# A change to a kernel

A Trainium2 kernel in raw Bass. Each change is traced through the code before it is run; then its result is given, and at the end why.

## The inputs

From the reference program:

~~~python
D_MODEL = 1024
BATCH = 1
SEQ = 256
DEPTH = 1
HEAD_DIM = 64
DSA_GROUPS = ((128, 1), (512, 4), (2048, 16))
DSA_HEADS_PER_GROUP = 4
DSA_HEADS = DSA_HEADS_PER_GROUP * len(DSA_GROUPS)
MOBA_HEADS = 8
MOBA_BLOCK = 256
MOBA_TOPK = 3
MOBA_Q_CHUNK = 64
D_FF = ((8 * D_MODEL // 3 + 127) // 128) * 128
DSA_WIDTH = DSA_HEADS * HEAD_DIM
MOBA_WIDTH = MOBA_HEADS * HEAD_DIM
DSA_OUT = DSA_HEADS_PER_GROUP * HEAD_DIM
IN_WIDTH = 3 * DSA_WIDTH + 3 * MOBA_WIDTH + 2 * D_MODEL
EPS = 1e-6
NEG = -1e30
f32 = jnp.float32
DEPTH_2 = 2
N_Q_A = 16
N_KV_A = 2
GROUP_A = N_Q_A // N_KV_A
WINDOW = 128
BLOCK = 128
N_H_B = 16
ROT_DIM = HEAD_DIM // 4
ROPE_THETA = 500000.0
D_FF_2 = -(-8 * D_MODEL // (3 * 256)) * 256
N_MIXERS = 2
N_A = (DEPTH_2 + 1) // 2
N_B = DEPTH_2 // 2
QKV_A = (N_Q_A + 2 * N_KV_A) * HEAD_DIM
QKV_B = 3 * N_H_B * HEAD_DIM
_drawn_inputs = setup_inputs
def setup_inputs(seed=0):
    out = dict(first_inputs(seed))
    for name, value in second_inputs(seed + 1).items():
        if name != "x":
            out[name + "_2"] = value
    return out
def setup_inputs(seed=0):
    import zlib
    import numpy as np
    out = dict(_drawn_inputs(seed))
    spreads = {}
    factors = {'norm_ffn1': 5.695,
     'norm_mix': 6.612,
     'norm_ffn2': 7.26,
     'norm_final': 2.768,
     'ada_b_2': 3.764,
     'norm1_g_2': 4.204,
     'q_norm_a_2': 8.0,
     'k_norm_a_2': 8.0,
     'sinks_a_2': 32.297,
     'norm2_g_2': 6.08}
    for name, (base, spread) in spreads.items():
        noise = np.random.default_rng([zlib.crc32(name.encode()), seed]).standard_normal(out[name].shape)
        drawn = base * np.exp(spread * noise) if base else spread * noise
        out[name] = __import__('jax').numpy.asarray(drawn.astype(out[name].dtype))
    for name, factor in factors.items():
        out[name] = (out[name] * factor).astype(out[name].dtype)
    return out
~~~

## The kernel

This version passes the check below. Parts that the changes do not touch are left out, as marked.

~~~python
from contextlib import ExitStack
import numpy as np
import concourse.bass as bass
from concourse import mybir
P = 128
S = 256
D = 1024
KD = D // P
FF = 2816
KF = FF // P
HD = 64
EPS = 1e-6
CH = 8
CW = CH * P
RAW = 6
RING = 7
HS = S + 64
FAR = 1e33
NEG = -1e30
ALU = mybir.AluOpType
ACT = mybir.ActivationFunctionType
F32 = mybir.dt.float32
F32R = mybir.dt.float32r
EXP_LN_SET = 6
# ... lines 25 to 31 stand in the diff
HEADS_A = 12
HEADS_B = 8
SLOPE_A = [2.0 ** (-8.0 * (h + 1) / HEADS_A) for h in range(HEADS_A)]
SLOPE_B = [2.0 ** (-8.0 * (h + 1) / HEADS_B) for h in range(HEADS_B)]
def by_output(outs, K, group, late):
    head, rest = outs[:group], outs[group:]
    order = [(o, k) for o in head for k in range(K - late)]
    order += [(o, k) for k in range(K - late, K) for o in head]
    return order + [(o, k) for o in rest for k in range(K)]
def in_groups(outs, *groups):
    order, a = [], 0
    for n in groups:
        order += [(o, k) for k in range(KD) for o in outs[a:a + n]]
        a += n
    return order + [(o, k) for o in outs[a:] for k in range(KD)]
def ffn_order(n):
    outs = [(f"{w}{n}", f) for f in range(KF) for w in ("gate", "up")]
    return in_groups(outs, 4, 4, 4) if n > 1 else in_groups(outs, 4)
def down_order(n):
    return by_output([(f"down{n}", m) for m in range(KD)], KF, 4, 2)
MIX1_OUTS = ([("ka", i) for i in range(6)] + [("va", i) for i in (0, 2, 4)] + [("qa", i) for i in (0, 2, 4, 1, 3, 5)]
             + [("kb", 0), ("vb", 0), ("qb", 0), ("kb", 1), ("qb", 1), ("kb", 2), ("vb", 2), ("qb", 2), ("kb", 3), ("qb", 3)]
             + [(w, i) for i in range(KD) for w in ("ga", "gb")])
def mix1_order():
    order = by_output(MIX1_OUTS[:6], KD, 3, KD)
    for w, i in MIX1_OUTS[6:]:
        pair = (0, 1) if w[0] == "v" else (0,)
        order += [((w, i + n), k) for k in range(KD) for n in pair]
    return order
def up_order():
    return [o for m in range(KD) for o in by_output([("upa", m)], 2, 0, 0) + by_output([("upb", m)], 4, 0, 0)]
MIX2_OUTS = [("k2", 0), ("v2", 0)] + [("q2", i) for i in range(KD)]
MIX3_OUTS = [(w, i) for i in range(KD) for w in ("k3", "v3", "q3")]
def heads_order(name):
    groups = (0, 1, 2, 3), (4, 5), (6, 7)
    order = [((name, m), k) for ks in (range(0, 3), range(3, LATE)) for group in groups for k in ks for m in group]
    return order + [((name, m), k) for m in range(KD) for k in range(LATE, KD)]
STAGES = (("ffn0", ffn_order(0)), ("down0", down_order(0)), ("mix1", mix1_order()), ("up", up_order()),
          ("wout", by_output([("wout", m) for m in range(KD)], KD, 4, KD)),
          ("ffn1", ffn_order(1)), ("down1", down_order(1)), ("mix2", in_groups(MIX2_OUTS, 3)), ("wo2", heads_order("wo2")),
          ("ffn2", ffn_order(2)), ("down2", down_order(2)), ("mix3", in_groups(MIX3_OUTS, 3)), ("wo3", heads_order("wo3")),
# ... lines 73 to 79 stand in the diff
    assert _n % CH == 0
    _n += len(_order)
LAST = {o: i for i, (o, k) in enumerate(TILES)}
FIRST = {o: i for i, (o, k) in reversed(list(enumerate(TILES)))}
PAIRED = ("va", "vb")
MARKS, END, CHUNK_END = set(), {}, []
for _o, _i in LAST.items():
    MARKS.add(_i + 1 if _o[0] in PAIRED and _o[1] % 2 == 0 else _i)
MARKS |= set(range(CH - 1, len(TILES), CH))
_rank = {i: n + 1 for n, i in enumerate(sorted(MARKS))}
for _o, _i in LAST.items():
    END[_o] = _rank[_i + 1 if _o[0] in PAIRED and _o[1] % 2 == 0 else _i]
CHUNK_END = [_rank[c * CH + CH - 1] for c in range(NW)]
NA = 2 * 6 * KD
def stream_order():
    seq, n = [], 0
    for c in range(NW):
        seq.append(("w", c))
        due = sum(share * min(max(c - a, 0), b - a) / (b - a) for a, b, share in ADA_SPANS)
        while n < min(NA, int(due + 1e-6)):
            seq.append(("a", n))
            n += 1
    assert n == NA
    return seq
SEQ = stream_order()
AT = {x: s for s, x in enumerate(SEQ)}
VEC = {}
for _name, _n in (("g_ffn1", 8), ("g_mix", 8), ("g_ffn2", 8), ("g_fin", 8), ("n1", 16), ("n2", 16), ("adab", 96),
                  ("gq", 1), ("gqp", 1), ("gk", 1), ("gkp", 1), ("sink", 16)):
    VEC[_name] = (sum(n for _, n in VEC.values()), _n)
NVEC = sum(n for _, n in VEC.values())
CON = {}
for _name, _n in (("ident", P), ("ones", P), ("perm", P), ("tri", P), ("dmask", 3 * P), ("mask2", S), ("blk", 2),
                  ("invf", 1), ("dist", 4 * S)):
    CON[_name] = (sum(n for _, n in CON.values()), _n)
# ... lines 115 to 142 left out
def part_count(c):
    return c + 1 + HALVED
# ... lines 145 to 150 left out
SQUARES = [2 if s == 3 else 1 for s in range(7)]
# ... lines 152 to 184 left out
assert all(c % RING == (RING - 1 if o > 0 else 0) and -16 <= o <= 16 for c, o in NUDGED.items())
# ... lines 186 to 188 left out
def two_blocks(nc: bass.Bass, x_in, stream, ada, con_in, c_in, pos_in, out):
    with ExitStack() as ctx:
# ... lines 191 to 197 left out
        wlo = sb("wlo", [P, RING * CW + 32], F32R)
# ... lines 199 to 203 left out
        hhi = sb("hhi", [P, KD, HS], F32R)
# ... lines 205 to 220 left out
        ps = ctx.enter_context(nc.psum_tensor("ps", [P, 8, 512], F32))
# ... lines 222 to 281 left out
        first_in = [sem(f"first_in{i}") for i in range(2 * HALVED)]
        x_part = [sem(f"x_part{i}") for i in range(len(X_PARTS) - 1)]
        cond_in, pos_in_sem, con_all, stored = (sem(n) for n in ("cond_in", "pos_in", "con_all", "stored"))
        hi_done, lo_done, gemm, ada_done = (sem(n) for n in ("hi_done", "lo_done", "gemm", "ada_done"))
# ... lines 286 to 304 left out
        def ring(w, c, a=0, b=CW):
            o = c % RING * CW + 16 + NUDGED.get(c, 0)
            return w[:, o + a:o + b]
# ... lines 308 to 332 left out
            return mod[:, layer, o + m:o + m + 1]
        def res_bank(r, m):
            if r in (0, 1):
                return (4 + m) % 8, 0
            if r in (2, 4, 6):
                return m, 0
            return (((5, 0, 1, 2) if r == 3 else (0, 1, 2, 3))[m // 2], m % 2 * S)
        def gu_pair(n, f):
            return 2 * ((FFN_OFF[n] + f) % 4)
        def scaled_no(n, f):
            return (n * KF if n < 2 else 2 * KF + RAW_F * (n - 2)) + f + 1
        def rs_area(s):
            if s == 0:
                return ps[:, 0, S:2 * S]
            return ps[:, 2 * ((FFN_OFF[s // 2] + 3) % 4) + 1 if s % 2 == 0 else 7, :]
        def mix1_bank(o):
            n = MIX1_OUTS.index(o)
            return n if n < 6 else (n - 6) % 3
        def mix2_bank(o):
            return (0, 1, 5, 3, 4, 6, 0, 1, 5, 0)[MIX2_OUTS.index(o)]
        def mix3_bank(o):
            n = MIX3_OUTS.index(o)
            return (5, 6)[n - 3] if n in (3, 4) else n % 3
        def tokens(tt):
            return slice(P * tt, P + 2 * P * tt)
        block = ctx.enter_context(nc.Block())
        @block.sync
        def _(e):
            def load_x(i):
                a, b = (NVEC + X_PARTS[i] * S if i else 0), NVEC + X_PARTS[i + 1] * S
                e.dma_start(vx[:, a:b], x_in[:, a:b]).then_inc(x_part[i], 16)
            load_x(0)
            for s, (kind, n) in enumerate(SEQ):
                slot = s % RAW
                if s < HALVED:
# ... lines 368 to 375 stand in the diff
                        if kind0 == "w":
                            e.wait_ge(lo_done, part_count(n0))
# ... lines 378 to 385 stand in the diff
                    e.dma_start(con[:], con_in).then_inc(con_all, 16)
                    e.dma_start(pos[:], pos_in).then_inc(pos_in_sem, 16)
            for m in range(KD):
                e.wait_ge(x_new, 6 * KD + m + 1)
                e.dma_start(out[m * P:(m + 1) * P, :], x[:, m, :]).then_inc(stored, 16)
            e.wait_ge(stored, 16 * KD)
        def landed(e, s):
            slot = s % RAW
            e.wait_ge(raw_in[slot], 16 * (s // RAW + (slot >= HALVED)))
        @block.tensor
        def _(e):
            at = [0]
            def tiles(upto, begin, operand):
                while at[0] < upto:
                    i = at[0]
                    o, kt = TILES[i]
                    c, j = divmod(i, CH)
                    bank = begin(o, i == FIRST[o])
                    r_hi, r_lo = operand(o, kt)
                    if j == 0:
                        e.wait_ge(hi_done, part_count(c))
                    if o[0] in PAIRED:
                        wh, wl = (ring(w, c, j * P, (j + 2) * P) for w in (whi, wlo))
                        for tt in range(2):
                            b, x_hi, x_lo = bank[:, tt * S:tt * S + S], r_hi[:, tt * P:tt * P + P], r_lo[:, tt * P:tt * P + P]
                            e.matmul(b, x_hi, wh, start=kt == 0 and tt == 0, stop=False, skip_group_check=True)
                            if j == 0 and tt == 0:
                                e.wait_ge(lo_done, part_count(c))
                            e.matmul(b, x_hi, wl, start=False, stop=False, skip_group_check=True)
                            mm = e.matmul(b, x_lo, wh, start=False, stop=kt == KD - 1, skip_group_check=True)
                        at[0] = i + 2
                    else:
                        wh, wl = (ring(w, c, j * P, (j + 1) * P) for w in (whi, wlo))
                        shared = o[0] in ("wo2", "wo3") and o[1] % 2 == 1
                        e.matmul(bank, wh, r_hi, start=i == FIRST[o] and not shared, stop=False, skip_group_check=True)
                        e.matmul(bank, wh, r_lo, start=False, stop=False, skip_group_check=True)
                        if j == 0:
                            e.wait_ge(lo_done, part_count(c))
                        mm = e.matmul(bank, wl, r_hi, start=False, stop=i == LAST[o], skip_group_check=True)
                        at[0] = i + 1
                    if at[0] - 1 in MARKS:
                        mm.then_inc(gemm, 1)
            def normed(s, n, anew=False):
                seen = set()
                def operand(o, kt):
# ... lines 431 to 435 left out
                            e.wait_ge(sh_lo, s - 2)
                    return hhi[:, kt, 0:n], hlo[:, kt, 0:n]
                return operand
            def sums(s):
                n, bank = SQUARES[s], rs_area(s)
                if s in PARTED:
                    if s == 0:
                        e.wait_ge(onesr_ok, 1)
                    e.wait_ge(sr_hi, part_no(s))
                    e.matmul(bank[:, 0:S], onesr[:], sr[:, 0, :], start=True, stop=False, skip_group_check=True)
                    e.wait_ge(sr_lo, part_no(s))
                    e.matmul(bank[:, 0:S], onesr[:], sr[:, 1, :], start=False, stop=True, skip_group_check=True).then_inc(rs_sum, 1)
                else:
                    e.wait_ge(ss_done, sum_no(s, KD - 1, n - 1))
                    for i in range(n):
                        mm = e.matmul(bank[:, i * S:(i + 1) * S], k("ones"), ss[i][:], start=True, stop=True, skip_group_check=True)
                    mm.then_inc(rs_sum, 1)
            def root_columns():
                e.wait_ge(rb_done, 2)
                for tt in range(2):
                    mm = e.matmul(ps[:, 7, tt:tt + 1], Rb[:, tt * P:(tt + 1) * P], k("ident", 0, 1), start=True, stop=True, skip_group_check=True)
                mm.then_inc(rt_sum, 1)
                e.wait_ge(rt_sum, 1)
            def first_chunks():
                outs = [o for o, kt in TILES[:4]]
                for kt in range(2 * HALVED):
                    e.wait_ge(h_hi, row_no(0, kt))
                    e.wait_ge(h_lo, row_no(0, kt))
                    e.wait_ge(hi_done, kt + 1)
                    banks = [ps[:, gu_pair(0, f) + (w[0] == "u"), 0:S] for w, f in outs]
                    c, j = divmod(4 * kt, CH)
                    for i, bank in enumerate(banks):
                        wh = ring(whi, c, (j + i) * P, (j + i + 1) * P)
                        e.matmul(bank, wh, hhi[:, kt, 0:S], start=kt == 0, stop=False, skip_group_check=True)
                        e.matmul(bank, wh, hlo[:, kt, 0:S], start=False, stop=False, skip_group_check=True)
                    e.wait_ge(lo_done, kt + 1)
                    for i, bank in enumerate(banks):
                        mm = e.matmul(bank, ring(wlo, c, (j + i) * P, (j + i + 1) * P), hhi[:, kt, 0:S], start=False, stop=False, skip_group_check=True)
                    if kt % 2:
                        mm.then_inc(gemm, 1)
                at[0] = HALVED * CH
            def ffn(n):
                s, c0 = FFN_S[n], C0[f"ffn{n}"] * CH
                def begin(o, new):
                    w, f = o
                    up = w[0] == "u"
                    if new:
                        if f >= 4 and not up:
                            if n < 2 or f < RAW_F + 4:
                                e.wait_ge(gu_scaled, scaled_no(n, f - 4))
                            else:
                                e.wait_ge(hid_f, n * KF + f - 3)
                        if f == 3 and up and n:
                            e.wait_ge(rb_done, s + 1)
                        if n == 2 and f == 0 and up:
                            e.wait_ge(x_new, (s - 1) * KD + 2)
                    return ps[:, gu_pair(n, f) + up, 0:S + 2 if f < RAW_F and n > 1 or f == COLS_F and n == 0 else S]
                operand = normed(s, S + 2 if n > 1 else S)
                if n == 0:
                    first_chunks()
                    tiles(COLS_AT, begin, operand)
                    e.wait_ge(cols_ok, 1)
                    rows = operand
                    def operand(o, kt):
                        rows(o, kt)
                        return (hhi[:, kt, 0:S + 2], hlo[:, kt, 0:S + 2]) if o[1] == COLS_F else rows(o, kt)
                tiles(c0 + SUM_AT[s], begin, operand)
                sums(s)
                if n > 1:
                    tiles(c0 + 8 * CH, begin, operand)
                    operand = normed(s, S, True)
                tiles(c0 + 44 * CH, begin, operand)
            def down(n):
                c0 = C0[f"down{n}"] * CH
                r = RES.index(f"down{n}")
                seen = set()
                def begin(o, new):
# ... lines 513 to 525 left out
                tiles(c0 + 22 * CH, begin, operand)
            def turn(dst, src, n):
                for j in range(n):
                    mm = e.transpose(dst[:, j * P:(j + 1) * P], src(j), k("ident"))
                return mm
            def times_values(pT, value, first, last):
                bank = ps[:, 7, :]
                for tt, cols in enumerate((slice(0, S), slice(P, S))):
                    for hh in range(2):
                        mm = e.matmul(bank[HD * hh:HD * hh + HD, cols], value(tt, hh), pT(hh)[:, S * tt:S + P * tt],
                                      start=first and tt == 0, stop=last and tt == 1, skip_group_check=True)
                return mm
            def mix1():
                c0 = C0["mix1"] * CH
                operand = normed(1, S)
                def begin(o, new):
# ... lines 542 to 550 left out
                    bank = mix1_bank(MIX1_OUTS[n])
                    return ps[:, bank, :] if o[0] in PAIRED else ps[:, bank, 0:S]
                def upto(tick, tile=0):
                    tiles(c0 + tick * CH + tile, begin, operand)
                def scores(u):
# ... lines 556 to 560 left out
                    for part in range(2):
                        for hh in range(2):
                            half = slice(HD * hh, HD * hh + HD)
                            mm = e.matmul(ps[:, 3 + hh, P * part:P + 2 * P * part], q1[half, i, P * part:P * part + P], k1[half, i, 0:P + P * part],
                                          start=True, stop=True, skip_group_check=True)
                    mm.then_inc(s1_done, 1)
                def keys_first(u):
# ... lines 568 to 571 left out
                    for hh in range(2):
                        for j in range(3):
                            mm = e.transpose(ps[:, 6 - hh, j * P:(j + 1) * P], sA[:, hh, g % 2 if jp is None else g, j * P:(j + 1) * P], k("ident"))
                    mm.then_inc(t1_done, 1)
# ... lines 576 to 597 left out
            def up():
# ... lines 599 to 612 left out
                tiles((C0["up"] + 6) * CH, begin, operand)
            def wout():
# ... lines 615 to 626 left out
                tiles((C0["wout"] + 8) * CH, begin, operand)
# ... lines 628 to 642 left out
            def mix2():
                c0 = C0["mix2"] * CH
# ... lines 645 to 660 left out
                def upto(tick, tile=0):
                    tiles(c0 + min(tick * CH + tile, 10 * CH), begin, operand)
                    if tick >= 10:
                        tiles(c0 + tick * CH + tile, *products)
                def turn_queries(n, w1, w2):
# ... lines 666 to 670 left out
                    bank = ps[:, 2, :]
                    e.matmul(bank[:, 0:S], k("perm"), w1, start=True, stop=True, skip_group_check=True)
                    for tt in range(2):
                        mm = e.matmul(bank[:, S + 2 * tt:S + 2 * tt + 2], w2[:, tt * P:(tt + 1) * P], k("blk"), start=True, stop=True,
                                      skip_group_check=True)
                    mm.then_inc(x2_done, 1)
                def key_roots():
                    e.wait_ge(dgk_ok, 1)
                    e.wait_ge(du2, 2)
                    for hh in range(2):
                        mm = e.matmul(ps[HD * hh:HD * hh + HD, 2, 0:S], k("ones", 0, HD), dgk[:, hh, :], start=True, stop=True,
                                      skip_group_check=True)
                    mm.then_inc(kb2_done, 1)
                def scores(i):
# ... lines 685 to 690 left out
                    for part in range(2):
                        for hh in range(2):
                            half = slice(HD * hh, HD * hh + HD)
                            mm = e.matmul(ps[:, 3 + hh, P * part:P + 2 * P * part], q2[half, i, P * part:P * part + P], kT2[half, 0:P + P * part],
                                          start=True, stop=True, skip_group_check=True)
                    mm.then_inc(s2_done, 1)
                def keys_first(i):
# ... lines 698 to 704 left out
                    for j in range(6):
                        dst = ps[:, 6, j * P:(j + 1) * P] if j < 4 else ps[:, 7, (j - 2) * P:(j - 1) * P]
                        o = (1, 2 + P, 2 + 2 * P)[j % 3]
                        mm = e.transpose(dst, s2[:, i % 4, j // 3, o:o + P], k("ident"))
                    mm.then_inc(t2_done, 1)
# ... lines 710 to 741 left out
            def mix3():
                c0 = C0["mix3"] * CH
# ... lines 744 to 758 left out
                def upto(tick, tile=0):
                    tiles(c0 + min(tick * CH + tile, 24 * CH), begin, operand)
                    if tick >= 24:
                        tiles(c0 + tick * CH + tile, *products)
                def turn_values(i):
# ... lines 764 to 767 left out
                    for j in range(2):
                        mm = e.transpose(ps[:, 3 + j, 3 * P:4 * P], vt3[:, i % 2, 1, j * P:(j + 1) * P], k("ident"))
                    mm.then_inc(vT3_done, 1)
                def scores(i):
# ... lines 772 to 775 left out
                    for part in range(2):
                        for hh in range(2):
                            half = slice(HD * hh, HD * hh + HD)
                            mm = e.matmul(ps[:, 3 + hh, S * part:S + P * part], k3[half, b, 1, P * part:P * part + P], q3[half, b, 1, P * part:S],
                                          start=True, stop=True, skip_group_check=True)
                    mm.then_inc(z3_done, 1)
                def behind(i):
                    for hh in range(2):
# ... lines 784 to 790 left out
                        for part in range(2):
                            e.matmul(c[:, 0:3 * P], trir[:, 0, :], zr3[:, n, part, :], start=part == 0, stop=False, skip_group_check=True)
                        for part in range(2):
                            mm = e.matmul(c[:, P:S], trir[:, 1, :], zr3[:, n, part, S:3 * P], start=False, stop=part == 1, skip_group_check=True)
                        mm.then_inc(c3_done, 1)
# ... lines 796 to 819 left out
            for _ in range(WARM):
                mm = e.matmul(ps[:, 7, 0:S], Rb[:, 0:P], Rb[:], start=True, stop=True, skip_group_check=True)
            mm.then_inc(warmed, 1)
# ... lines 823 to 836 left out
        def _(e):
            at = [HALVED]
            def lo(upto):
                while at[0] < len(SEQ) and (SEQ[at[0]][0] == "a" or SEQ[at[0]][1] <= upto):
                    s = at[0]
                    kind, n = SEQ[s]
                    slot = s % RAW
                    at[0] += 1
                    if kind == "w":
                        e.wait_ge(hi_done, part_count(n))
                        e.tensor_tensor(ring(wlo, n), raw[:, slot, :], ring(whi, n).bitcast(F32), ALU.subtract).then_inc(lo_done, 1)
                    else:
                        layer, j = divmod(n, 6 * KD)
                        landed(e, s)
                        if n == 0:
                            e.wait_ge(cond_ok, 1)
                        e.tensor_tensor_reduce(raw[:, slot, :], raw[:, slot, :], cond[:], 1.0, v("adab", n), ALU.mult, ALU.add,
                                               mod[:, layer, j:j + 1]).then_inc(ada_done, 1)
            def first_lo(i):
                c, w = i // 2, CW // 2
                a = slice(i % 2 * w, (i % 2 + 1) * w)
                e.wait_ge(hi_done, i + 1)
                e.tensor_tensor(ring(wlo, c)[:, a], raw[:, c, a], ring(whi, c)[:, a].bitcast(F32), ALU.subtract).then_inc(lo_done, 1)
            def operand_lo(s, m):
                e.wait_ge(h_hi, row_no(s, m))
                e.scalar_tensor_tensor(hlo[:, m, 0:S], x[:, m, :], gain(s, m), hhi[:, m, 0:S].bitcast(F32), ALU.mult, ALU.subtract).then_inc(h_lo, 1)
# ... lines 863 to 866 left out
            def row_lo(s, m):
                e.wait_ge(h_hi, row_no(s, m, True))
                e.scalar_tensor_tensor(hlo[:, m, 0:S], tb[:, m % 3, :], shift_of(s, m), hhi[:, m, 0:S].bitcast(F32), ALU.add,
# ... lines 870 to 878 left out
            def residual(r, m):
                b, o = res_bank(r, m)
                e.wait_ge(gemm, END[(RES[r], m | 1 if r in (3, 5) else m)])
# ... lines 882 to 884 left out
            def residuals(r, ms, c):
                for m in ms:
                    residual(r, m)
                lo(c)
# ... lines 889 to 894 left out
            def variance(s):
                bank = rs_area(s)
                e.wait_ge(rs_sum, s + 1)
                var = e.tensor_scalar(R2[:], bank[:, 0:S], 1.0 / D, EPS, ALU.mult, ALU.add)
                if SQUARES[s] == 2:
                    v_step.mark(var)
                    e.wait_ge(v_step.sem, v_step.n)
                    var = e.scalar_tensor_tensor(tb[:, 2, :], R2[:], EPS * D, bank[:, S:2 * S], ALU.mult, ALU.add)
# ... lines 903 to 937 left out
                if j == 0:
                    v_step.mark(g)
                    e.wait_ge(v_step.sem, v_step.n)
                    e.tensor_tensor(gfin[:], gmod[:, 0, 0, :], v("g_fin", 0, KD), ALU.mult)
                e.tensor_copy(shift[:, layer, half, :, 0], mod[:, layer, o:o + KD]).then_inc(mod_ok, 1)
            def shift_lo(j):
                layer, half = divmod(j, 2)
                e.wait_ge(sh_hi, j + 1)
                e.tensor_tensor(hlo[:, :, S:S + 2], shift[:, layer, half, :, :], hhi[:, :, S:S + 2].bitcast(F32), ALU.subtract).then_inc(sh_lo, 1)
            def scale_gu(n, f):
                p, b = gu_pair(n, f), f % 3
                if n > 1 and f >= RAW_F:
                    return
                e.wait_ge(gemm, END[(f"up{n}", f)])
                if f == 0:
                    e.wait_ge(rb_done, FFN_S[n] + 1)
                if f >= 3:
                    e.wait_ge(hid_lo, n * KF + f - 2)
                if n > 1:
                    e.tensor_copy(bcol[:, b, :], ps[:, p:p + 2, S])
                e.tensor_tensor(gu[:, b, :, :], ps[:, p:p + 2, 0:S], Rb[:].unsqueeze(1).to_broadcast([P, 2, S]), ALU.mult).then_inc(gu_scaled, 1)
            def hidden(n, f):
                b = f % 3
                e.wait_ge(sg_done, n * KF + f + 1)
                if n > 1 and f >= RAW_F:
                    e.wait_ge(hid_lo, n * KF + f - 2)
                    h = e.tensor_tensor(hidf[:, b, :], ps[:, gu_pair(n, f) + 1, 0:S], sg[:, b, :], ALU.mult)
                elif n > 1:
                    h = e.scalar_tensor_tensor(hidf[:, b, :], gu[:, b, 1, :], bcol[:, b, 1:2], sg[:, b, :], ALU.add, ALU.mult)
                else:
                    h = e.tensor_tensor(hidf[:, b, :], gu[:, b, 1, :], sg[:, b, :], ALU.mult)
                h.then_inc(hid_f, 1)
            def hidden_lo(n, f):
                e.wait_ge(hid_hi, n * KF + f + 1)
# ... lines 972 to 989 stand in the diff
                    for f in scale_at.get(t - 1, ()):
                        hidden_lo(n, f)
                    if n == 0 and t == 30:
                        rope_angles()
                    if n == 0 and t == 32:
                        rope_tables()
            def down(n):
                c0 = C0[f"down{n}"]
                r = RES.index(f"down{n}")
                for t in range(22):
                    if t == 0:
                        scale_gu(n, 21)
                        lo(c0 + 3)
                        hidden(n, 21)
                    if t == 1:
                        lo(c0 + 4)
                        hidden_lo(n, 21)
                    if t == 2 and 0 < n < 4 and r < 6:
                        modulate(r - 2)
                    if t in DOWN_AT:
                        residuals(r, DOWN_AT[t], c0 + t + 3)
                    lo(c0 + t + 3)
                    if t == 3 and 0 < n < 4 and r < 6:
                        shift_lo(r - 2)
                residuals(r, (7,), c0 + 25)
            def rope_angles():
                pi = float(np.pi)
                c1 = 6.28125
                c2 = float(np.float32(np.floor((2 * pi - c1) * 2 ** 20) / 2 ** 20))
                c3 = float(np.float32(2 * pi - c1 - c2))
                edge = 3.1415925
                magic = 1.5 * 2 ** 23
                a, b, c = rt[:, 0, :], rt[:, 1, :], rt[:, 2, :]
                e.wait_ge(con_all, 16)
# ... lines 1024 to 1043 left out
            def mix1():
                c0 = C0["mix1"]
                def scaled(o):
                    w, i = o
                    e.wait_ge(gemm, END[o])
# ... lines 1049 to 1102 left out
                for t in range(46):
# ... lines 1104 to 1112 left out
                    lo(c0 + t + 3)
# ... lines 1114 to 1129 left out
            def up():
                c0 = C0["up"]
                def merged(m):
                    i = m % 2
                    bank = (4, 6, 2, 0)[m % 4]
                    e.wait_ge(gemm, END[("upb", m)])
# ... lines 1136 to 1139 left out
                    e.tensor_tensor(mg[:, i, 0, :], ps[:, bank, 0:S], gr[:, 0, m, :], ALU.mult)
                    v_step.mark(e.tensor_tensor(mg[:, i, 1, :], ps[:, bank + 1, 0:S], gr[:, 1, m, :], ALU.mult))
# ... lines 1142 to 1146 left out
                for t in range(6):
                    for m in MERGE_AT.get(t, ()):
                        merged(m)
                    lo(c0 + t + 3)
# ... lines 1151 to 1156 left out
                lo(c0 + 9)
            def wout():
                c0 = C0["wout"]
                for t in range(1, 8):
                    if t in WOUT_AT:
                        residuals(1, WOUT_AT[t], c0 + t + 3)
                    lo(c0 + t + 3)
                residuals(1, (7,), c0 + 11)
            def mix2():
                c0 = C0["mix2"]
                e.tensor_scalar(nsink[:], v("sink", 0, 16), -1.0, None, ALU.mult).then_inc(nsink_ok, 1)
                def plain(o, dst, bias):
                    e.wait_ge(gemm, END[o])
                    if o == ("k2", 0):
                        e.wait_ge(rb_done, 4)
                    bank = ps[:, mix2_bank(o), :]
                    e.tensor_copy(bias, bank[:, S:S + 1])
                    e.tensor_tensor(dst, bank[:, 0:S], Rb[:], ALU.mult).then_inc(plain2, 1)
                def partner(n, w, sin, st):
                    bank = ps[:, 2, :]
# ... lines 1177 to 1179 left out
                    e.tensor_tensor(w, bank[:, 0:S], rope[:, sin, :], ALU.mult)
                    e.tensor_scalar(st[:, 20:24], bank[:, S:S + 4], 1.0 / HD, EPS, ALU.mult, ALU.add).then_inc(du2, 1)
# ... lines 1182 to 1218 left out
                for t in range(1, 18):
# ... lines 1220 to 1244 left out
                    lo(c0 + t + 3)
# ... lines 1246 to 1258 left out
                lo(c0 + 21)
            def mix3():
                c0 = C0["mix3"]
                def plain(o):
# ... lines 1263 to 1265 left out
                    e.wait_ge(gemm, END[o])
# ... lines 1267 to 1273 left out
                    bank = ps[:, mix3_bank(o), :]
                    e.tensor_scalar(st3[:, b, j:j + 1], bank[:, S:S + 1], HD ** -0.5 if w[0] == "q" else 1.0, None, ALU.mult)
                    e.tensor_tensor((k3, q3, vt3)[j][:, b, 0, :], bank[:, 0:S], Rb[:], ALU.mult).then_inc(plain3, 1)
# ... lines 1277 to 1301 left out
                for t in range(1, 32):
# ... lines 1303 to 1314 left out
                        softplus(i - 1)
                    lo(c0 + t + 3)
                    if t == 1:
                        sums_lo(5)
                    if phase == 0 and 0 < i <= KD:
                        masked(i - 1)
                        if i > 2:
                            heads_lo(i - 3)
                        if i > 1:
                            logs(i - 2)
                    if phase == 2 and 0 < i < KD:
                        low_part(i - 1)
                    if t == 26:
                        low_part(KD - 1)
                    if t == 27:
                        heads_lo(KD - 2)
                        logs(KD - 1)
                    if t == 29:
                        heads_lo(KD - 1)
                    if t == 25:
                        modulate(3)
                    if t == 27:
                        shift_lo(3)
                for ms in ((2, 3), (4, 5), (6, 7)):
                    residuals(5, ms, c0 + 34)
                lo(c0 + 35)
            e.memset(Rb[:], 0.0).then_inc(zeroed, 1)
            e.wait_ge(zeroed, 1)
            nothing = Rb[:, 0:2 * KD].rearrange("p (m t) -> p m t", m=KD)
            e.tensor_copy(hhi[:, :, S:S + 2], nothing)
            e.tensor_copy(hlo[:, :, S:S + 2], nothing).then_inc(cols_ok, 1)
            v_step.mark(e.memset(R1[:, 0:P], 1.0))
            e.wait_ge(v_step.sem, v_step.n)
            e.tensor_copy(onesr[:], R1[:, 0:P]).then_inc(onesr_ok, 1)
            v_step.mark(e.memset(shift[:], 0.0))
# ... lines 1350 to 1357 stand in the diff
            up()
            wout()
            ffn(1)
            down(1)
            mix2()
            ffn(2)
            down(2)
            mix3()
            ffn(3)
            down(3)
        @block.scalar
        def _(e):
            at = [HALVED]
            def hi(upto):
                while at[0] < len(SEQ) and (SEQ[at[0]][0] == "a" or SEQ[at[0]][1] <= upto):
                    s = at[0]
                    kind, n = SEQ[s]
                    at[0] += 1
                    if kind == "w":
                        landed(e, s)
                        if n >= RING:
                            e.wait_ge(gemm, CHUNK_END[n - RING])
                        e.activation(ring(whi, n), raw[:, s % RAW, :], ACT.Copy).then_inc(hi_done, 1)
            def first_hi(i):
                c, w = i // 2, CW // 2
                a = slice(i % 2 * w, (i % 2 + 1) * w)
                e.wait_ge(first_in[i], 16)
                e.activation(ring(whi, c)[:, a], raw[:, c, a], ACT.Copy).then_inc(hi_done, 1)
            def exp_ln_table():
                e.add_instruction(mybir.InstLoadActFuncSet(name=nc.get_next_instruction_name(), act_func_set_id=EXP_LN_SET))
            def operand_hi(s, m):
                if s == 0:
                    e.wait_ge(x_part[X_PART_OF[m]], 16)
                else:
                    e.wait_ge(x_new, (s - 1) * KD + m + 1)
                e.activation(hhi[:, m, 0:S], x[:, m, :], ACT.Copy, scale=gain(s, m)).then_inc(h_hi, 1)
            def rows_hi(s, c, per, part):
                for m in range(part * KD // 2, (part + 1) * KD // 2):
                    e.wait_ge(t_done, anew_no(s, m))
                    e.wait_ge(gemm, CHUNK_END[c + ((m + 1) * per - 1) // KD])
                    e.activation(hhi[:, m, 0:S], tb[:, m % 3, :], ACT.Identity, bias=shift_of(s, m)).then_inc(h_hi, 1)
# ... lines 1399 to 1404 left out
            def operands(s, ms):
                for m in ms:
                    operand_hi(s, m)
# ... lines 1408 to 1424 left out
            def shift_hi(j):
                layer, half = divmod(j, 2)
                e.wait_ge(mod_ok, j + 1)
                e.wait_ge(gemm, END[(f"up{(j + 1) // 2 + 1}", 21)] if j != 1 and j != 3 else END[(("q2", 7), ("q3", 7))[j // 2]])
                e.activation(hhi[:, :, S:S + 2], shift[:, layer, half, :, :], ACT.Copy).then_inc(sh_hi, 1)
            def gated(n, f):
                b = f % 3
                if n > 1 and f >= RAW_F:
                    e.wait_ge(gemm, END[(f"up{n}", f)])
# ... lines 1434 to 1441 left out
            def ffn(n):
                s, c0 = FFN_S[n], C0[f"ffn{n}"]
                at_root = 2 if n else 5
                scale_at = SCALE_AT[min(n, 2)]
                for t in range(44):
                    if t == at_root:
# ... lines 1448 to 1452 left out
                    hi(c0 + t + 4)
# ... lines 1454 to 1467 left out
            def down(n):
                c0 = C0[f"down{n}"]
                r = RES.index(f"down{n}")
                for t in range(22):
                    if t == 0:
                        gated(n, 21)
                    hi(c0 + t + 4) if t not in DOWN_AT else None
# ... lines 1475 to 1480 left out
                    if t in DOWN_AT:
                        if r < 6:
                            operands(r + 1, DOWN_AT[t])
                        hi(c0 + t + 4)
                if r < 6:
                    operands(r + 1, (7,))
                    hi(c0 + 26)
            def mix1():
                c0 = C0["mix1"]
                def values(i, o):
                    e.wait_ge(gemm, END[o])
                    if i == 0:
                        e.wait_ge(rt_done, 1)
                    bank = ps[:, mix1_bank(o), :]
                    for tt in range(2):
                        t = e.activation(v1[:, tt, i * P:(i + 2) * P], bank[:, tt * S:tt * S + S], ACT.Copy, scale=rtok[:, tt:tt + 1])
# ... lines 1497 to 1518 left out
                for t in range(46):
# ... lines 1520 to 1527 left out
                    hi(c0 + t + 4)
# ... lines 1529 to 1548 left out
            def up():
# ... lines 1550 to 1553 left out
                for t in range(6):
# ... lines 1555 to 1561 left out
                    hi(c0 + t + 4)
                merged_hi(6)
                merged_hi(7)
                hi(c0 + 10)
                exp_ln_table()
            def wout():
                c0 = C0["wout"]
                for t in range(1, 8):
                    if t in WOUT_AT:
                        operands(2, WOUT_AT[t])
                    hi(c0 + t + 4)
                operands(2, (7,))
                hi(c0 + 12)
            def mix2():
# ... lines 1576 to 1604 left out
                for t in range(1, 18):
# ... lines 1606 to 1623 left out
                    hi(c0 + t + 4)
# ... lines 1625 to 1636 left out
                hi(c0 + 22)
            def mix3():
# ... lines 1639 to 1673 left out
                    e.wait_ge(pv3_done, i + 1)
                    e.activation(o3hi[:, i, :], ps[:, 7, 0:S], ACT.Copy).then_inc(o3_hi, 1)
                for t in range(1, 32):
                    i, phase = divmod(t - 1, 3)
                    if t == 2:
                        estimate(5)
                    if t == 3:
                        for w in ("k3", "v3", "q3"):
                            shifted(w, 0)
                    elif t > 3 and i < KD:
                        shifted(("k3", "v3", "q3")[phase], i)
                    if phase == 2 and 0 < i < KD:
                        high_part(i - 1)
                    if t == 26:
                        high_part(KD - 1)
                    hi(c0 + t + 4)
                    if t == 1:
                        sums_hi(5)
                    if phase == 0 and 0 < i <= KD:
                        if i > 2:
                            heads_hi(i - 3)
                        values(i - 1)
                        log_terms(i - 1)
                        if i > 1:
                            exps(i - 2)
                    if t == 27:
                        heads_hi(KD - 2)
                        exps(KD - 1)
                    if t == 29:
                        heads_hi(KD - 1)
                    if t == 26:
                        shift_hi(3)
                    if t - 24 in WO2_AT:
                        operands(6, WO2_AT[t - 24])
                for ms in ((2, 3), (4, 5), (6, 7)):
# ... lines 1709 to 1720 stand in the diff
            down(0)
            mix1()
            up()
            wout()
            ffn(1)
            down(1)
            mix2()
            ffn(2)
            down(2)
            mix3()
            ffn(3)
            down(3)
        @block.gpsimd
        def _(e):
            def sums(s, ms):
                for m in ms:
                    for i in range(SQUARES[s]):
                        e.wait_ge(sq_done, square_no(s, m, i))
                        if m > 1:
                            e.wait_ge(ss_done, sum_no(s, m - 1, i))
                        e.tensor_tensor(ss[i][:], sq[i][:, m % 2, :], ss[i][:], ALU.add).then_inc(ss_done, 1)
            def biases():
                e.wait_ge(con_all, 16)
                e.wait_ge(gemm, END[("down0", 7)])
                for j, (g, slope) in enumerate(BIAS_OF):
                    if j >= BIASES:
                        e.wait_ge(low1, 2 * (j - BIASES) + 2)
                    e.tensor_scalar(bias1[:, j % BIASES, :], k("dist", g * S, S), -slope, None, ALU.mult).then_inc(bias1_ok, 1)
            def close(m):
                if m == 0:
                    e.wait_ge(rf_done, 1)
                    e.wait_ge(h_lo, row_no(3, KD - 1))
                p_step.mark(e.tensor_tensor(x[:, m, :], x[:, m, :], Rf[:], ALU.mult))
                e.wait_ge(p_step.sem, p_step.n)
                e.tensor_scalar(x[:, m, :], x[:, m, :], v("g_fin", m), None, ALU.mult).then_inc(x_closed, 1)
# ... lines 1756 to 1792 left out
def layout(inputs):
# ... lines 1794 to 1808 left out
    stream = np.empty((NW, P, CH, P), np.float32)
    for i, ((name, m), kt) in enumerate(TILES):
        stream[i // CH, :, i % CH, :] = w[name][kt * P:(kt + 1) * P, m * P:(m + 1) * P]
# ... lines 1812 to 1843 left out
~~~

## The check

Each version is built for the chip and then run in the instruction-level simulator with its race detector on. The run must end, and the outputs must be finite and agree with the reference within bounds. A version can fail by a data race, a semaphore race, a deadlock, NaN or inf, wrong values, a read of memory that it has not written, or a refusal by the build. The simulator fills memory that was never written with NaN and refuses most reads of bytes that still belong to an earlier tile. The race detector takes semaphore waits and drains, with what follows from them, as order. Queue order serves between TensorE's matmuls and transposes, except in the row-tile case below; on another engine it does not order a compute instruction's write after an earlier compute instruction's read, whatever the distance. It also counts as data races, when nothing orders them, two engines on one PSUM bank and 32-partition quadrant, reads included; two matmuls from different row tiles of one tiling mode into one bank and quadrant; and two Pool instructions in which different Q7 cores both read or both write the same 16 partitions, the cores being counted from each operand's start partition. A wait on an engine's compute instruction covers its earlier compute instructions. Most reads of SBUF or PSUM bytes last written under another tensor's name are refused, padding included.

## Change 1, to the kernel above

~~~diff
--- before.py
+++ after.py
@@ -25,7 +25,7 @@
 WARM = 4
 LATE = 6
 TURNS = 3
-HALVED = 3
+HALVED = 4
 ADA_SPANS = ((20, 66, 30), (126, 190, 42), (226, 274, 24))
 X_PARTS = (0, 1, 2, 3, 4, 6, 8)
 X_PART_OF = (0, 1, 2, 3, 4, 4, 5, 5)
@@ -73,7 +73,7 @@
           ("ffn3", ffn_order(3)), ("down3", down_order(3)))
 TILES = [t for _, order in STAGES for t in order]
 NW = len(TILES) // CH
-assert len(TILES) % CH == 0
+assert len(TILES) % CH == 0 and 2 * HALVED == KD
 C0, _n = {}, 0
 for _name, _order in STAGES:
     C0[_name] = _n // CH
@@ -368,8 +368,8 @@
                     w = CW // 2
                     for i in range(2):
                         e.dma_start(raw[:, s, i * w:(i + 1) * w], stream[s][:, i * w:(i + 1) * w]).then_inc(first_in[2 * s + i], 16)
-                        if 2 * s + i < 4:
-                            load_x(2 * s + i + 1)
+                        if 2 * s + i < 4 or 2 * s + i == 5:
+                            load_x(min(2 * s + i + 1, 5))
                 else:
                     if s >= RAW:
                         kind0, n0 = SEQ[s - RAW]
@@ -378,8 +378,6 @@
                         else:
                             e.wait_ge(ada_done, n0 + 1)
                     e.dma_start(raw[:, slot, :], (stream if kind == "w" else ada)[n]).then_inc(raw_in[slot], 16)
-                if s == HALVED - 1:
-                    load_x(5)
                 if s == 16:
                     e.dma_start(cond[:], c_in).then_inc(cond_in, 16)
                 if s == 24:
@@ -972,18 +970,20 @@
                 e.tensor_tensor(hidlo[:, f, :], hidf[:, f % 3, :], hidhi[:, f, :].bitcast(F32), ALU.subtract).then_inc(hid_lo, 1)
             def ffn(n):
                 s, c0 = FFN_S[n], C0[f"ffn{n}"]
-                at_root = 2 if n else 6
+                at_root = 2 if n else 5
                 scale_at = SCALE_AT[min(n, 2)]
                 for t in range(44):
                     if t == at_root:
                         variance(s)
+                        if n == 0:
+                            lo(c0 + t + 3)
                         inverse(s)
                     if n > 1 and t in ROWS_AT[s]:
                         rows_anew(s, ROWS_AT[s].index(t))
                     for f in scale_at.get(t, ()):
                         scale_gu(n, f)
                     lo(c0 + t + 3)
-                    if n < 2 and t == (0 if n else 3):
+                    if n < 2 and t == (0 if n else 4):
                         sums_lo(s)
                     for f in scale_at.get(t, ()):
                         hidden(n, f)
@@ -1350,8 +1350,7 @@
             e.wait_ge(x_part[0], 16)
             for m in range(KD):
                 operand_lo(0, m)
-                if m < 2 * HALVED:
-                    first_lo(m)
+                first_lo(m)
             ffn(0)
             down(0)
             mix1()
@@ -1709,12 +1708,9 @@
                     operands(6, ms)
                 hi(c0 + 36)
             exp_ln_table()
-            for m in range(2 * HALVED):
+            for m in range(KD):
                 operand_hi(0, m)
                 first_hi(m)
-            operand_hi(0, 6)
-            operand_hi(0, 7)
-            hi(3)
             for m in range(3):
                 squares(0, m)
             ffn(0)
~~~

### Trace

1. The diff, hunk by hunk.
- `HALVED = 4` resizes `first_in` to 8. It moves the start of `at` in `hi` and `lo`, changes `part_count`, `landed` and the `first_chunks` range, and sets `at[0] = HALVED * CH` = 32.
- The assert adds `2 * HALVED == KD`, which is 8 == 8.
- Sync: `load_x(5)` moves into the half-chunk loop, and the old `if s == HALVED - 1` goes.
- Vector `ffn`: `at_root` goes 6 to 5 for n = 0, a `lo` is added between `variance` and `inverse`, and `sums_lo` moves from t = 3 to t = 4.
- Vector start: `first_lo(m)` now runs for all eight m.
- Scalar start: `operand_hi` and `first_hi` run for all eight, and `operand_hi(0, 6)`, `operand_hi(0, 7)` and `hi(3)` go.

2. Is each x part loaded exactly once? With q = 2s+i, q = 0, 1, 2, 3 load parts 1, 2, 3, 4. q = 4 loads nothing, q = 5 loads min(6, 5) = 5, and q = 6, 7 load nothing. Part 0 goes first. `X_PARTS` has six parts, so each is loaded once. Rows 6 and 7 wait on `x_part[5]`, as `X_PART_OF` says.

3. Raw slots. For s = 3 the two halves now increment `first_in[6]` and `first_in[7]`. `landed` for s = 9 (slot 3) gives 16*(1+0) = 16, and s = 9 is the first increment of `raw_in[3]`. For s = 4 it gives 16*(0+1) = 16, right. Slot reuse: s = 6 waits `lo_done >= part_count(0)` = 5, while chunk 0 is finished at 2, so this is conservative. s = 9 waits for part_count(3) = 8, exactly the eight `first_lo`. Chunk 4 gives 9, which is 8 halves plus one. These counts hold.

4. Scalar and Vector starts. `first_hi(7)` has c = 3 and the second half, waits `first_in[7]`, and writes ring slot 3, which nothing used before. `first_lo(7)` waits `hi_done >= 8`. `hi` and `lo` start at s = 4, so chunk 3 is not converted twice and the removed `hi(3)` is covered. Its waits were `landed(e, 3)`, now `first_in[6]` and `first_in[7]`.

5. Tile layout in `first_chunks`. `in_groups(outs, 4)` gives gate0, up0, gate1, up1 for k = 0..7 with k outermost, so tiles 0..31. For kt = 7, divmod(28, 8) = (3, 4), and the four weights sit at j = 4..7. The data match: `hi_done >= 8` and `lo_done >= 8` are the right waits for the second half of chunk 3. All matmuls there carry `stop=False`, kt = 7 included. Does the missing stop spoil the values? The Trainium skill (PSUM page) says `last_mm` behaves as flag 0, so the sums are complete, and every matmul has `skip_group_check=True`. Nothing further is read into that.

6. Increments of `gemm` there. The code is `if kt % 2: mm.then_inc(gemm, 1)`, so one increment each at kt = 1, 3, 5, 7, attached to the last matmul of the trip. That matches the chunk ends 7, 15, 23, 31. What does `MARKS` expect? `for _o, _i in LAST.items(): MARKS.add(...)` adds the last tile of every output (for an even `va` or `vb`, its odd partner's). For the first four outputs these are the k = 7 tiles: gate0 at 28, up0 at 29, gate1 at 30, up1 at 31. With the chunk ends, the marks through 31 are 7, 15, 23, 28, 29, 30, 31: seven of them.

7. Before the change `first_chunks` covered kt 0..5 (tiles 0..23, three increments, ranks 1..3), and `tiles` ran 24..31 with `if at[0] - 1 in MARKS`, adding four at 28, 29, 30, 31. Total seven. Now `first_chunks` covers everything to 31 with four increments, and `tiles` resumes at 32. From there on `gemm` is three below the rank that `_rank`, `END` and `CHUNK_END` assign.

8. Does anything restore the three? `tiles` increments once per mark from 32 onward, and no printed line adds more. `MARKS` does not depend on `HALVED`.

9. Where does it bite? First waits: END[("up0", 0)] = 5. `gemm` is 4 after `first_chunks`. Tensor goes on with gate2 (tiles 32..39, mark 39), making 5, and `scale_gu(0, 0)` passes. up2 has true rank 9. `gemm` reads 6 once up2 is finished, 8 after up3 and 9 after gate4, whose `begin` needs only `gu_scaled >= 1`. up1 needs 7, met after gate3. The f = 6 begin needs `gu_scaled >= 3`, hence gemm 9, met by then. So this part limps on with the Vector waits merely late.

10. The ring: `hi(n)` waits CHUNK_END[n-7]. CHUNK_END[3] = 7 is required by chunk 10 and is met once chunk 6 is done (4 + 3 = 7). Chunks 4 to 9 need only ranks 1 to 3 at most, so Tensor reaches chunk 6. No stop there by itself. All `gemm` waits become stricter, never weaker, so the deficit releases no access too early and opens no race.

11. The end. Let T be `len(MARKS)`. The last tile belongs to down3, so END[("down3", 7)] = T. Vector's `down(3)` ends with `residuals(r, (7,), c0 + 25)`, and `residual` executes `e.wait_ge(gemm, END[(RES[r], m | 1 if r in (3, 5) else m)])`. Tensor can issue at most T - 3 increments. That wait can never pass, so `x_new` for m = 7 never arrives and Sync's `e.wait_ge(x_new, 6 * KD + m + 1)` also waits for ever. A stage boundary may block sooner, where Tensor waits for work that itself waits on a rank; many of those `begin` bodies are left out.

12. Remaining places. The added `lo(c0 + 5 + 3)` = `lo(8)` needs `hi_done` for chunk 8, which Scalar issues by `hi(c0 + 4 + 4)` at t = 4, before its own root at t = 5. Chunk 8 waits `gemm >= CHUNK_END[1]` = 2, met. `variance` writes R2, and `lo` writes only the ring's wlo, or raw and mod for ada entries, so R2 survives. The scalar side of `sums_lo` is left out.

13. Weighing. Three `gemm` increments (tiles 28, 29, 30) are lost on every schedule, while the waits still count them. The layout, slots and x parts hold. The forecast is a hang, at the latest on the final residual and possibly earlier, with no wrong read before it.

Verdict before the run: it deadlocks (chance of passing: 3 in 100).

### Result

The version deadlocked.

~~~text
DeadlockException: Deadlock detected!
simulate(): machine quiescent with 33 timeline(s) still parked — deadlock:
  core 0 I-12466: parked on SemWait { wait: SyncWait { sync_type: semaphore, id: 126, ant_name: Some("gemm"), wait_mode: sem_ge_imm, wait_value: Some(75), wait_reg: None }, receive_overhead_ns: 7 }
  core 0 I-15093: parked on SemWait { wait: SyncWait { sync_type: semaphore, id: 130, ant_name: Some("x_new"), wait_mode: sem_ge_imm, wait_value: Some(8), wait_reg: None }, receive_overhead_ns: 8 }
  core 0 I-17185: parked on SemWait { wait: SyncWait { sync_type: semaphore, id: 131, ant_name: Some("sq_done"), wait_mode: sem_ge_imm, wait_value: Some(16), wait_reg: None }, receive_overhead_ns: 8 }
[cut]
~~~

## Trying a fix

Steps 6 and 7 found this: marks 28, 29 and 30 post nothing. Through down0 `MARKS` holds 47 + 28 = 75, so END[("down0", 7)] is 75; `gemm` stops at 72. That residual parks, and `x_new` 8 never arrives. `sq_done` 16 likely follows.

~~~diff
--- before.py
+++ after.py
@@ -469,7 +469,7 @@
                     e.wait_ge(lo_done, kt + 1)
                     for i, bank in enumerate(banks):
-                        mm = e.matmul(bank, ring(wlo, c, (j + i) * P, (j + i + 1) * P), hhi[:, kt, 0:S], start=False, stop=False, skip_group_check=True)
-                    if kt % 2:
-                        mm.then_inc(gemm, 1)
+                        mm = e.matmul(bank, ring(wlo, c, (j + i) * P, (j + i + 1) * P), hhi[:, kt, 0:S], start=False, stop=kt == KD - 1, skip_group_check=True)
+                        if 4 * kt + i in MARKS:
+                            mm.then_inc(gemm, 1)
                 at[0] = HALVED * CH
             def ffn(n):
~~~

The increments now fall on tiles 7, 15, 23, 28, 29, 30 and 31, each on its tile's last matmul, so `gemm` again equals the rank when `tiles` resumes at 32. `stop` is restored on the last k as in `tiles`. The new risk is a fault the late waits hid: `scale_gu` may now run sooner, and `SUM_AT` and the scalar `sums_hi` are left out. The counts printed agree, so passing is likely. Chance of passing: 85 in 100.

The patched version passed the check.

The run confirms the cause: the patch cures the fault, without added order or lost overlap; it was not run on a chip. "`gemm` stops at 72" is likely false: 72 is the value after down0, and mix1's marks 7 and 15 likely bring 74, since the row waits in `normed` are left out. The printed wait for 75 is that of the residual; `biases` waits on the same rank, and neither can pass. The `stop` edit had no run of its own.

## Why change 1 failed

The rule comes from the code: `_rank`, `END` and `CHUNK_END` count one `gemm` increment per entry of `MARKS`, so whatever issues the tiles has to post one at each mark. In the kernel before the change, `first_chunks` stopped after tile 23, where every mark is a chunk end, and `tiles` issued 24 to 31 under `if at[0] - 1 in MARKS`. A chip would hang too (not run), since the increments do not exist.

The trace in hindsight. The forecast was right, by the real cause. Steps 6 and 7 decided it, and both hold. Steps 9 and 10 hold when recounted: up0 has rank 5, up1 rank 7, up2 rank 9, and `CHUNK_END[3]` is 7. Step 11 gave the end of `down(3)` only as an upper bound and left an earlier stop open; the result settles it at the end of down0. That place could be counted from `down_order`, `mix1_order` and `operand_hi`; the row wait inside `normed`, the `x_new` increment in `residual` and some `begin` bodies rest on left-out lines. The slot, x-part and ring counts of steps 2 to 5 fit the patched version, which passed.

To carry over. When a hand-written prologue takes over more tiles from a general loop, count the semaphore increments it issues against the table that numbers the waits, including marks that fall inside a chunk and not only at its end.
